# A change to a kernel

A Trainium2 kernel in Tile. Each change is traced through the code before it is run; then its result is given, and at the end why.

## The inputs

From the reference program:

~~~python
D_MODEL = 1024
BATCH = 1
SEQ = 512
DEPTH = 2
HEAD_DIM = 64
N_BRANCH = 4
BRANCH_WIDTH = D_MODEL // N_BRANCH
POOL_WINDOWS = (2, 4, 8, 16)
N_POOL_GROUPS = len(POOL_WINDOWS)
POOL_GROUP = BRANCH_WIDTH // N_POOL_GROUPS
CONV_K = 3
MOBA_HEADS = BRANCH_WIDTH // HEAD_DIM
MOBA_BLOCK = 256
MOBA_TOPK = 3
MOBA_Q_CHUNK = 64
FOX_HEADS = BRANCH_WIDTH // HEAD_DIM
FOX_Q_BLOCK = 128
D_FF = 4 * D_MODEL
ROPE_THETA = 500000.0
ROPE_DIM = HEAD_DIM // 4
ALPHA = (2 * DEPTH) ** 0.25
BETA = (8 * DEPTH) ** -0.25
LN_EPS = 1e-5
FORGET_BIAS_INIT = 2.0
IN_SPLIT_WIDTHS = (BRANCH_WIDTH,) * 10 + (FOX_HEADS, N_BRANCH * D_MODEL)
IN_WIDTH = 10 * BRANCH_WIDTH + FOX_HEADS + N_BRANCH * D_MODEL
FORGET_COL0 = 10 * BRANCH_WIDTH
kernel_name = "hybrid_parallel_pool_conv_moba_fox_block"
_drawn_inputs = setup_inputs
def setup_inputs(seed: int = 0) -> dict:
    key = jax.random.key(seed)
    ks = jax.random.split(key, 24)
    f32 = jnp.float32
    nrm = lambda k, shape, s: jax.random.normal(k, shape, f32) * s
    x = jax.random.normal(ks[0], (BATCH, SEQ, D_MODEL), f32)
    c = jax.random.normal(ks[1], (BATCH, D_MODEL), f32)
    offsets = jax.random.randint(ks[2], (BATCH, 1), 0, 1024, dtype=jnp.int32)
    positions = jnp.arange(SEQ, dtype=jnp.int32)[None, :] + offsets
    w_ada = nrm(ks[3], (DEPTH, D_MODEL, 6 * D_MODEL), D_MODEL ** -0.5)
    b_ada = nrm(ks[4], (DEPTH, 6 * D_MODEL), 0.01)
    w_in = nrm(ks[5], (DEPTH, D_MODEL, IN_WIDTH), D_MODEL ** -0.5)
    b_in_raw = nrm(ks[6], (DEPTH, IN_WIDTH), 0.01)
    forget_b = FORGET_BIAS_INIT + nrm(ks[7], (DEPTH, FOX_HEADS), 0.1)
    b_in = jnp.concatenate([b_in_raw[:, :FORGET_COL0], forget_b,
                            b_in_raw[:, FORGET_COL0 + FOX_HEADS:]], axis=-1)
    w_pool = nrm(ks[8], (DEPTH, N_POOL_GROUPS, POOL_GROUP, POOL_GROUP), POOL_GROUP ** -0.5)
    pool_scale = 1.0 + nrm(ks[9], (DEPTH, BRANCH_WIDTH), 0.02)
    conv_w = nrm(ks[10], (DEPTH, CONV_K, BRANCH_WIDTH), CONV_K ** -0.5)
    w_branch = nrm(ks[11], (DEPTH, N_BRANCH, BRANCH_WIDTH, D_MODEL), BRANCH_WIDTH ** -0.5)
    w_o = nrm(ks[12], (DEPTH, D_MODEL, D_MODEL), BETA * D_MODEL ** -0.5)
    ln1_g = 1.0 + nrm(ks[13], (DEPTH, D_MODEL), 0.02)
    ln1_b = nrm(ks[14], (DEPTH, D_MODEL), 0.02)
    w_up = nrm(ks[15], (DEPTH, D_MODEL, D_FF), D_MODEL ** -0.5)
    b_up = nrm(ks[16], (DEPTH, D_FF), 0.01)
    w_down = nrm(ks[17], (DEPTH, D_FF, D_MODEL), BETA * D_FF ** -0.5)
    ln2_g = 1.0 + nrm(ks[18], (DEPTH, D_MODEL), 0.02)
    ln2_b = nrm(ks[19], (DEPTH, D_MODEL), 0.02)
    return {"x": x, "c": c, "positions": positions, "w_ada": w_ada, "b_ada": b_ada,
            "w_in": w_in, "b_in": b_in, "w_pool": w_pool, "pool_scale": pool_scale,
            "conv_w": conv_w, "w_branch": w_branch, "w_o": w_o, "ln1_g": ln1_g, "ln1_b": ln1_b,
            "w_up": w_up, "b_up": b_up, "w_down": w_down, "ln2_g": ln2_g, "ln2_b": ln2_b}
def setup_inputs(seed=0):
    import zlib
    import numpy as np
    out = dict(_drawn_inputs(seed))
    spreads = {}
    factors = {'b_ada': 3.251, 'pool_scale': 22.263, 'b_up': 8.0}
    for name, (base, spread) in spreads.items():
        noise = np.random.default_rng([zlib.crc32(name.encode()), seed]).standard_normal(out[name].shape)
        drawn = base * np.exp(spread * noise) if base else spread * noise
        out[name] = __import__('jax').numpy.asarray(drawn.astype(out[name].dtype))
    for name, factor in factors.items():
        out[name] = (out[name] * factor).astype(out[name].dtype)
    return out
~~~

## The kernel

This version passes the check below. Parts that the changes do not touch are left out, as marked.

~~~python
from contextlib import ExitStack, nullcontext
import concourse.bass as bass
import concourse.tile as tile
from concourse import mybir
from concourse._compat import with_exitstack
F32 = mybir.dt.float32
F32R = mybir.dt.float32r
BF16 = mybir.dt.bfloat16
I32 = mybir.dt.int32
AF = mybir.ActivationFunctionType
ALU = mybir.AluOpType
AX = mybir.AxisListType
PSUM = bass.MemoryType.PSUM
P = 128
D = 1024
T = 512
NT = T // P
KD = D // P
DEPTH = 2
FF = 4096
ALPHA = (2 * DEPTH) ** 0.25
EPS = 1e-5
C_IDENT, C_ICNT, C_IW, C_INV, C_MASK, C_TRI = 0, 128, 160, 162, 163, 291
NCONST = 419
NKEPT = 163
UNITS = 25
RAW_BUFS = 2
WHL_BUFS = 4
WHB_BUFS = 2
AW_BUFS = 3
T2_BUFS = 5
T2_SLOT = 2304
W_SLOT = 2112
CP_PAD = 40
NH = 4
ATT_RATE = 1.25
ATT_RATE2 = 1.35
V_RATE = 0.75
SOON = 2
AHEAD = 200
AV_LATER = 1
ROT_FLUSH = 1
ADA_IN = 0.5
ADA_G0 = 0
ADA_GATES = 3.0
ADA_FOX = 2.4
ADA_UP = 2.2
MOD_ACT = 238
XN_ACT = 0b01
HELD_WHL = 0
IN_ORDER = 1
O_OUTER = 3
D_OUTER = 27
GROUPS = [(0, 1), (1, 1), (2, 2), (4, 2), (6, 1), (7, 1)]
START = [(t[0], int(t[1])) for t in (
    "x3 b0 p0 x0 x1 x2 L0 L1 L2 n3 A0 N3 m0 m1 B0 n2 N0 N1 c0 N2 A1 S0 t0 B1 W0 v0 S1 A2 W1 t1 v1 L3 L4 B2 M0 Q0 "
    "M1 W2 S2 A3 t2 v2 t3 B3 v3 Q1 t4 M2 W3 Q2 S3 L5 W4 M3 v4 Q3 t5 A4 B4 M4 v5 W5 S4 A5 W6 t6 Q4 M5 B5 Q5 W7 "
    "v6 S5 t7 v7 M6 R0 k0 Q6 M7 Q7").split()]
STOP = 0
PINNED = "VST"
@with_exitstack
def decoder_kernel(ctx, tc, x, c, positions, w_ada, b_ada, w_in, b_in, w_pool, pool_scale, conv_w,
                   w_branch, w_o, ln1_g, ln1_b, w_up, b_up, w_down, ln2_g, ln2_b, consts, out):
    nc = tc.nc
    G = nc.gpsimd
    pinned = set()
    class Engine:
        def __init__(self, letter, engine):
            self.letter, self.engine = letter, engine
        def __getattr__(self, name):
            f = getattr(self.engine, name)
            if self.letter not in pinned:
                return f
            def g(*args, **kwargs):
                return tc.keep_in_program_order(f(*args, **kwargs))
            return g
    V, S, TE = Engine("V", nc.vector), Engine("S", nc.scalar), Engine("T", nc.tensor)
    cp = ctx.enter_context(tc.tile_pool(name="cp", bufs=1))
    up = ctx.enter_context(tc.tile_pool(name="up", bufs=UNITS))
    wp = ctx.enter_context(tc.tile_pool(name="wp", bufs=1))
    tp = ctx.enter_context(tc.tile_pool(name="tp", bufs=T2_BUFS))
    sp = ctx.enter_context(tc.tile_pool(name="sp", bufs=6))
    cp.tile([P, CP_PAD], F32, name="pad")
    pp = ctx.enter_context(tc.tile_pool(name="pp", bufs=1, space=PSUM))
    cnt = [0]
    def nm(s):
        cnt[0] += 1
        return f"{s}_{cnt[0]}"
    def unit(shape=(P, 1024), dt=F32):
        return up.tile(list(shape), dt, tag="unit", name=nm("unit"))
    def t2(n=512, dt=F32):
        bytes_ = 2 if dt == BF16 else 4
        return tp.tile([P, T2_SLOT // bytes_], dt, tag="t2", name=nm("t2"))[:, 0:n]
    def small(n=1, tag="s1"):
        return sp.tile([P, n], F32, tag=tag, name=nm("s"))
    PB = {"mm": 3, "br": 1, "S": 2, "tr": 2}
    def bank(tag):
        return pp.tile([P, 512], F32, tag=tag, name=nm("ps_" + tag), bufs=PB[tag])
    def rd(ap):
        return ap.bitcast(F32)
    def split(hi, lo, src):
        S.copy(hi, src)
        V.tensor_tensor(lo, src, rd(hi), op=ALU.subtract)
    last_mm = [None]
    def mm3(ps, wh, wl, ah, al, first, last):
        TE.matmul(ps, wh, ah, start=first, stop=False)
        TE.matmul(ps, wh, al, start=False, stop=False)
        last_mm[0] = TE.matmul(ps, wl, ah, start=False, stop=last)
    def load(dst, src):
        ins = nc.sync.dma_start(dst, src)
        if ordered[0]:
            tc.keep_in_program_order(ins)
            ordered[1] = ins.ins.name
        else:
            tc.add_manual_dep(ins.ins, ordered[1], mybir.DependencyInfo(
                mybir.DependencyClass.NoSync, mybir.DependencyReason.DATA), reason="after the start")
        return ins
    ordered = [True, None]
    later = []
    def flush_stores():
        while later:
            G.dma_start(*later.pop(0))
    c8 = cp.tile([KD, P], F32, name="c8")
    cst = cp.tile([P, NKEPT], F32, name="cst")
    cst2 = t2()[:, 0:NCONST - NKEPT]
    S.dma_start(c8, c[0].rearrange("(r p) -> r p", p=P))
    S.dma_start(cst, consts[:, 0:NKEPT])
    aw0 = []
    for a in range(2):
        aw0.append(unit((P, 4, 2, P)))
        for q in range(2):
            S.dma_start(aw0[a][:, :, q],
                        w_ada[0, 512 * a:512 * a + 512, q * D:q * D + P].rearrange("(k p) m -> p k m", p=P))
    posi = t2(dt=I32)
    ident = cst[:, C_IDENT:C_IDENT + P]
    mhalf = cp.tile([P, 1], F32, name="mhalf")
    G.memset(mhalf, -0.5)
    uT = wp.tile([P, KD, 2, T], F32R, name="uT")
    HALF = [slice(0, 512), slice(512, 1024)]
    scol, ccol = cp.tile([P, KD], F32, name="scol"), cp.tile([P, KD], F32, name="ccol")
    ps = bank("tr")
    TE.transpose(ps[:, :KD], c8, ident[:KD, :KD])
    V.tensor_copy(ccol, ps[:, :KD])
    S.activation(scol, ccol, AF.Tanh, scale=0.5)
    V.tensor_scalar(scol, scol, 1.0, 0.5, op0=ALU.add, op1=ALU.mult)
    V.tensor_tensor(scol, scol, ccol, op=ALU.mult)
    def mean_rstd(xt, sums):
        nmean, rstd = small(), small()
        if len(sums) == 2:
            V.tensor_scalar(nmean, sums[0], sums[1], -1.0 / D, op0=ALU.add, op1=ALU.mult)
        else:
            V.tensor_scalar(nmean, sums[0], -1.0 / D, None, op0=ALU.mult)
        S.activation(t2(1024, BF16), xt, AF.Square, bias=nmean, accum_out=rstd)
        return nmean, rstd
    def finish_rstd(rstd):
        V.tensor_scalar(rstd, rstd, 1.0 / D, EPS, op0=ALU.mult, op1=ALU.add)
        G.tensor_tensor(rstd, rstd, mhalf, op=ALU.pow)
    def statistics(xt, by_act):
        if by_act:
            s0, mean, rstd = small(), small(), small()
            S.activation(t2(1024, BF16), xt, AF.Identity, scale=-1.0 / D, accum_out=s0)
            S.activation(t2(1024, BF16), xt, AF.Square, bias=s0, accum_out=rstd)
            V.tensor_scalar(mean, s0, -1.0, None, op0=ALU.mult)
            finish_rstd(rstd)
            return mean, rstd
        st, mv, rstd = small(12, "bn"), small(2, "mv"), small()
        for h in range(2):
            V.bn_stats(st[:, 6 * h:6 * h + 6], xt[:, HALF[h]])
        V.bn_aggr(mv, st.rearrange("p (a b) -> p a b", a=2))
        V.tensor_scalar(rstd, mv[:, 1:2], EPS, None, op0=ALU.add)
        G.tensor_tensor(rstd, rstd, mhalf, op=ALU.pow)
        return mv, rstd
    def normalize(xt, mv, rstd, by_act):
        if by_act:
            nb = small()
            V.tensor_scalar(nb, mv[:, 0:1], rstd, -1.0, op0=ALU.mult, op1=ALU.mult)
            S.activation(xt, xt, AF.Identity, bias=nb, scale=rstd)
        else:
            V.tensor_scalar(xt, xt, mv[:, 0:1], rstd, op0=ALU.subtract, op1=ALU.mult)
    maskb = cp.tile([P, T], BF16, name="maskb")
    tri = cp.tile([P, P], F32R, name="tri")
    ones32 = cp.tile([P, 2], F32, name="ones32")
    ones = cp.tile([P, P], F32R, name="ones")
    V.tensor_scalar(ones32, ident[:, 0:2], 0.0, 1.0, op0=ALU.mult, op1=ALU.add)
    def constants():
        V.tensor_scalar(ones, ident, 0.0, 1.0, op0=ALU.mult, op1=ALU.add)
        G.memset(maskb[:, 0:T - P], 0.0)
        V.tensor_copy(maskb[:, T - P:T], cst2[:, C_MASK - NKEPT:C_MASK - NKEPT + P])
        V.tensor_copy(tri, cst2[:, C_TRI - NKEPT:C_TRI - NKEPT + P])
    B_IN, B_GATE, B_UP, B_CONV, B_PS, B_ADA = 0, 20, 52, 84, 90, 92
    ADA_ROW = {0: B_ADA, 1: B_ADA + 8, 3: B_ADA + 16, 4: B_ADA + 24}
    cols, hgate, qbias, stage = [], [], [], []
    def bias_rows(l):
        st = unit()[:, 0:P]
        stage.append(st)
        def place(dst, src):
            if l:
                load(dst, src)
            else:
                G.dma_start(dst, src)
        def rows(dst, src, n):
            place(st[dst:dst + n, :], src.rearrange("(r p) -> r p", p=P))
        rows(B_ADA, b_ada[l, 0:2 * D], 16)
        rows(B_ADA + 16, b_ada[l, 3 * D:5 * D], 16)
        rows(B_IN, b_in[l, 0:2560], 20)
        rows(B_GATE, b_in[l, 2564:6660], 32)
        rows(B_UP, b_up[l], 32)
        place(st[B_CONV:B_CONV + 6, :], conv_w[l].rearrange("k (t p) -> (k t) p", p=P))
        rows(B_PS, pool_scale[l], 2)
    def bias_columns(l):
        st = stage[l]
        ps = bank("tr")
        n = B_ADA + 32
        TE.transpose(ps[:, :n], st[:n], ident[:n, :n])
        cl = cp.tile([P, n], F32, name=f"cols{l}")
        V.tensor_copy(cl, ps[:, :n])
        for ch in (1, 4):
            a = cl[:, ADA_ROW[ch]:ADA_ROW[ch] + KD]
            V.tensor_scalar(a, a, 1.0, None, op0=ALU.add)
        cols.append(cl)
        hg = cp.tile([P, 32], F32, name=f"hgate{l}")
        V.tensor_scalar(hg, cl[:, B_GATE:B_GATE + 32], 0.5, None, op0=ALU.mult)
        hgate.append(hg)
        qb = cp.tile([P, 18], F32, name=f"qb{l}")
        V.tensor_scalar(qb, cl[:, 0:18], 0.125, None, op0=ALU.mult)
        qbias.append(qb)
    dp = ctx.enter_context(tc.tile_pool(name="dp", bufs=1, space=bass.MemoryType.DRAM))
    xmid = dp.tile([2, T, D], F32, name="xmid")
    csd = dp.tile([P, 2, T], F32, name="csd")
    def angles():
        ang, kk = t2(), t2()
        V.tensor_copy(ang, posi)
        V.tensor_scalar(ang, ang, cst[:, C_INV:C_INV + 1], None, op0=ALU.mult)
        MAGIC = 12582912.0
        V.tensor_scalar(kk, ang, 0.15915494309189535, MAGIC, op0=ALU.mult, op1=ALU.add)
        V.tensor_scalar(kk, kk, MAGIC, None, op0=ALU.subtract)
        for part in (6.28125, 0.0019350051879882812, 3.0199159819812327e-07):
            V.scalar_tensor_tensor(ang, kk, -part, ang, op0=ALU.mult, op1=ALU.add)
        V.tensor_scalar(ang, ang, 3.1415925, -3.1415925, op0=ALU.min, op1=ALU.max)
        return ang, kk
    def rotary_tables(cossin, ang, kk):
        COS, SIN = cossin[:, 0], cossin[:, 1]
        S.activation(SIN, ang, AF.Sin)
        S.activation(kk, ang, AF.Sin, scale=0.5)
        V.tensor_tensor(kk, kk, kk, op=ALU.mult)
        V.tensor_scalar(COS, kk, -2.0, 1.0, op0=ALU.mult, op1=ALU.add)
        G.dma_start(csd, cossin)
    adac = [[None] * 6 for _ in range(DEPTH)]
    gate_row = [[None] * 6 for _ in range(DEPTH)]
    def ada_chunk(l, ch):
        acc = unit()
        gate = ch in (2, 5)
        if gate:
            G.memset(acc, 0.0)
            load(acc[0:1, :], b_ada[l:l + 1, ch * D:(ch + 1) * D])
        aws = []
        def load_next():
            h, k = divmod(len(aws), KD)
            aw = wp.tile([P, 512], F32, tag="aw", name=nm("aw"), bufs=AW_BUFS)
            c0 = ch * D + h * 512
            load(aw, w_ada[l, k * P:(k + 1) * P, c0:c0 + 512])
            aws.append(aw)
        for n in range(AW_BUFS):
            load_next()
        yield
        for n in range(2 * KD):
            h, k = divmod(n, KD)
            a = acc[:, h * 512:h * 512 + 512]
            if k == 0 and not gate:
                ins = V.tensor_scalar(a, aws[n], scol[:, 0:1], None, op0=ALU.mult)
            else:
                ins = V.scalar_tensor_tensor(a, aws[n], scol[:, k:k + 1], a, op0=ALU.mult, op1=ALU.add)
            if last_mm[0] is not None:
                tc.add_manual_dep(ins.ins, last_mm[0].ins.name, mybir.DependencyInfo(
                    mybir.DependencyClass.NoSync, mybir.DependencyReason.DATA), reason="behind the tile")
            if len(aws) < 2 * KD:
                load_next()
            yield
        hl = unit((P, 2, 512), F32R)
        up_, lo_ = slice(0, 64), slice(64, 128)
        for h in range(2):
            t = t2()[up_]
            S.copy(t, acc[lo_, HALF[h]])
            V.tensor_tensor(t, acc[up_, HALF[h]], t, op=ALU.add)
            S.copy(hl[up_, h], t)
            V.tensor_tensor(hl[lo_, h], t, rd(hl[up_, h]), op=ALU.subtract)
        yield
        if gate:
            row = unit()
            gate_row[l][ch] = row
        else:
            ac = cp.tile([P, KD], F32, name=f"ada{l}_{ch}")
            adac[l][ch] = ac
        def sums(h):
            ps = bank("br")
            TE.matmul(ps, ones, hl[:, h], start=True, stop=True)
            if gate:
                S.copy(row[:, HALF[h]], ps)
            else:
                d = t2().rearrange("p (t m) -> p t m", m=P)
                V.tensor_tensor(d, ps.rearrange("p (t m) -> p t m", m=P), ident.unsqueeze(1).broadcast_to([P, 4, P]),
                                op=ALU.mult)
                V.reduce_sum(ac[:, 4 * h:4 * h + 4], d, axis=AX.X)
                if h:
                    V.tensor_tensor(ac, ac, cols[l][:, ADA_ROW[ch]:ADA_ROW[ch] + KD], op=ALU.add)
        soon.append([0, lambda: sums(0)])
        soon.append([1, lambda: sums(1)])
    pending = []
    ada_debt = [0.0]
    def ada_step(rate=1):
        ada_debt[0] += rate
        while ada_debt[0] >= 1.0:
            ada_debt[0] -= 1.0
            while pending:
                try:
                    next(pending[0])
                    break
                except StopIteration:
                    pending.pop(0)
    def ada_flush():
        while pending:
            ada_step()
        soon_step(True)
    between = []
    soon = []
    def soon_step(all=False):
        for f in list(soon):
            f[0] -= 1
            if f[0] < 0 or all:
                soon.remove(f)
                f[1]()
    debt = [0.0]
    def between_step(rate):
        debt[0] += rate
        while debt[0] >= 1.0:
            debt[0] -= 1.0
            while between:
                try:
                    next(between[0])
                    break
                except StopIteration:
                    between.pop(0)
    def between_flush():
        while between:
            between_step(1)
    def inside(k, rate):
        if k % 4 == 0:
            ada_step(ada_rate[0] / 2)
        elif k % 4 == 2:
            between_step(rate / 2)
        elif k == 5:
            soon_step()
    def norm_tail(xt, gb, bb, ps):
        sums = [small(), small()]
        for h in range(2):
            cs = HALF[h]
            V.scalar_tensor_tensor(xt[:, cs], xt[:, cs], ALPHA, ps[h], op0=ALU.mult, op1=ALU.add,
                                   accum_out=sums[h])
        nmean, rstd = mean_rstd(xt, sums)
        t = unit()
        V.scalar_tensor_tensor(t, xt, nmean, gb, op0=ALU.add, op1=ALU.mult)
        finish_rstd(rstd)
        sums = [small(), small()]
        for h in range(2):
            cs = HALF[h]
            V.scalar_tensor_tensor(xt[:, cs], t[:, cs], rstd, bb[:, cs], op0=ALU.mult, op1=ALU.add,
                                   accum_out=sums[h])
        return sums
    def modulate(l, sc, sh, xt, sums, i):
        nmean, rstd = mean_rstd(xt, sums)
        finish_rstd(rstd)
        V.tensor_tensor(nmean, nmean, rstd, op=ALU.mult)
        xn = unit()
        for h in range(2):
            if XN_ACT >> h & 1:
                S.activation(xn[:, HALF[h]], xt[:, HALF[h]], AF.Identity, bias=nmean, scale=rstd)
            else:
                V.tensor_scalar(xn[:, HALF[h]], xt[:, HALF[h]], rstd, nmean, op0=ALU.mult, op1=ALU.add)
            ps = bank("tr")
            for j in range(4):
# ... lines 381 to 392 left out
    def slot(shape, dt, tag, bufs):
        n, size = 1, (W_SLOT if tag in ("raw", "whl") else 512)
        for d in shape:
            n *= d
        t = wp.tile([P, size], dt, tag=tag, name=nm(tag), bufs=bufs)[:, 0:n]
        if len(shape) == 2:
            return t.rearrange("p (a b) -> p a b", b=shape[1])
        return t.rearrange("p (a b c) -> p a b c", b=shape[1], c=shape[2])
    def load_raw(shape, parts, tag="raw"):
        raw = slot(shape, F32, tag, RAW_BUFS)
        for dst, src in parts:
            last_load[0] = load(dst(raw), src)
        return raw
    last_load = [None]
    def whl(shape):
        return slot(shape, F32R, "whl", WHL_BUFS)
    def kcols(w, c0, n):
        return w[:, c0:c0 + n].rearrange("(k p) m -> p k m", p=P)
    def col_weights(w, c0, n=256):
        raw = load_raw((KD, n), [(lambda r: r, kcols(w, c0, n))])
        for j in range(n // P):
            t = whl((2, KD, P))
            with tc.high_priority(AHEAD):
                split(t[:, 0], t[:, 1], raw[:, :, j * P:(j + 1) * P])
            yield t
    def project(w, tiles, evac, nh):
        heads = []
        for ci, c0 in enumerate(tiles):
            for j, t in enumerate(col_weights(w, c0)):
                idx = 2 * ci + j
                if idx < nh:
# ... lines 424 to 442 left out
    ada_rate = [0]
    def token_values(l, c0, n):
        w = w_in[l]
        raw = load_raw((KD, n), [(lambda r: r, kcols(w, c0, n))])
        th, tl = whl((KD, n)), whl((KD, n))
        split(th, tl, raw)
        v2 = [unit((P, 2, 2, 4, 64), F32R) for _ in range(2)]
        z = None
        if n > 256:
            z = small(16, "z")
            zb = small(4, "zb")
            load(zb, b_in[l:l + 1, c0 + 256:c0 + n].broadcast_to([P, n - 256]))
        for i in range(NT):
            ps = bank("mm")
            cs = slice(i * P, (i + 1) * P)
# ... lines 458 to 466 left out
    OWN = [slice(0, 64), slice(64, 128)]
    def stack_queries(src):
        q = unit((P, 2, T), F32R)
        for hh in range(2):
            own, other = OWN[hh], OWN[1 - hh]
            S.copy(q[own, hh], src[own])
            V.tensor_tensor(q[other, hh], src[own], rd(q[own, hh]), op=ALU.subtract)
        return q
# ... lines 475 to 490 left out
    def attention(qk, v2, second, ys, vbias, delay):
        def logits(pr, hh, pair):
# ... lines 493 to 502 left out
            for sps in banks:
                n = sps.shape[1]
                mxs.append(small())
                rows.append(t2()[:, :n])
                V.tensor_tensor_reduce(rows[-1], sps, maskb[:, T - n:T], -1.0, 3.0e38, ALU.add, ALU.min, mxs[-1])
            for mx, pr_ in zip(mxs, rows):
                sms.append(small())
                S.activation(pr_, pr_, AF.Exp, bias=mx, scale=-1.0, accum_out=sms[-1])
            for sm, pr_ in zip(sms, rows):
# ... lines 512 to 514 left out
        def transpose(pts, i, pr_):
            tps = bank("tr")
            for j in range(i + 1):
                TE.transpose(tps[:, j * P:(j + 1) * P], pr_[:, j * P:(j + 1) * P], ident)
            src = tps.rearrange("p (j q) -> p j q", q=P)
            n = min(i + 1, 2)
            qc = slice(i * P, (i + 1) * P)
            split(pts[0][:, 0:n, qc], pts[1][:, 0:n, qc], src[:, 0:n])
            if i > 1:
                qc = slice((i - 2) * P, (i - 1) * P)
                split(pts[2][:, 0, 0:i - 1, qc], pts[2][:, 1, 0:i - 1, qc], src[:, 2:i + 1])
        def values(pr, hh, pts):
            own, other = OWN[hh], OWN[1 - hh]
            av = bank("mm")
            for j in range(NT):
                w = v2[j // 2][:, j % 2, pr, 2 * hh:2 * hh + 2].rearrange("p b d -> p (b d)")
                for a in range(2):
                    p = pts[a][:, j, j * P:T] if j < 2 else pts[2][:, a, j - 2, (j - 2) * P:2 * P]
                    TE.matmul(av[:, j * P:T], w, p, start=j + a == 0, stop=j + a == NT)
            y = t2()
            S.copy(y[own], av[other])
            V.scalar_tensor_tensor(y[own], y[own], vbias[own, pr:pr + 1], av[own], op0=ALU.add, op1=ALU.add)
            split(ys[pr][own, 0], ys[pr][own, 1], y[own])
        todo = []
        def run():
            for f in list(todo):
                f[0] -= 1
                if f[0] < 0:
                    todo.remove(f)
                    f[1]()
        for _ in range(delay):
            yield
        for pr in range(2):
            ys[pr] = unit((P, 2, T), F32R)
            for hh in range(2):
                pts = [unit((P, 2, T), F32R) for _ in range(2)] + [unit((P, 2, 2, 2 * P), F32R)]
                for pair in ((0, 1), (2, 3)):
                    run()
                    rows = logits(pr, hh, pair)
                    for i, pr_ in rows:
                        todo.append([0, lambda pts=pts, i=i, pr_=pr_: transpose(pts, i, pr_)])
                    if pair[1] == NT - 1:
                        todo.append([AV_LATER, lambda pr=pr, hh=hh, pts=pts: values(pr, hh, pts)])
                    yield
# ... lines 559 to 562 left out
    def forget_rows(z, qk, second):
        mn, e, s, s2, acc = (small(16, "lf") for _ in range(5))
        V.tensor_scalar(mn, z, 0.0, None, op0=ALU.min)
        S.activation(e, z, AF.Abs)
        S.activation(e, e, AF.Exp, scale=-1.0)
        V.tensor_scalar(s, e, 2.0, None, op0=ALU.add)
        V.reciprocal(s, s)
        V.tensor_tensor(s, s, e, op=ALU.mult)
        V.tensor_tensor(s2, s, s, op=ALU.mult)
# ... lines 572 to 574 left out
        V.scalar_tensor_tensor(acc, acc, 1.0, s, op0=ALU.add, op1=ALU.mult)
        V.scalar_tensor_tensor(acc, acc, -2.0, mn, op0=ALU.mult, op1=ALU.add)
        before = small(16, "lf")
        G.memset(before[:, 0:4], 0.0)
        for i in range(1, NT):
            V.tensor_tensor(before[:, 4 * i:4 * i + 4], before[:, 4 * i - 4:4 * i], acc[:, 4 * i - 4:4 * i], op=ALU.add)
        parts = []
        for src in (acc, before):
            hl = [sp.tile([P, 16], F32R, tag="lh", name=nm("lh"), bufs=4) for _ in range(2)]
# ... lines 584 to 588 left out
        for a in range(4):
            TE.matmul(ps[:, 0:16], tri if a < 2 else ones, parts[a], start=a == 0, stop=a == 3)
        cum = small(16, "lf")
        V.tensor_copy(cum, ps[:, 0:16])
        ch = sp.tile([P, 16], F32R, tag="lh", name=nm("ch"), bufs=4)
        V.tensor_copy(ch, cum)
        c4 = cum.rearrange("p (i h) -> p i h", h=4)
        h4 = rd(ch).rearrange("p (i h) -> p i h", h=4)
        stg = unit((P, 2, NT, 4, 32))
        stq, stk = stg[:, 0], stg[:, 1]
        G.memset(stg, 0.0)
# ... lines 600 to 610 left out
        for a in range(2):
            ps = bank("tr")
            for i in range(NT):
                TE.transpose(ps[:, i * P:(i + 1) * P], stg[:, a, i].rearrange("p h c -> p (h c)"), ident)
            for pr in range(2):
                if a == 0:
                    second[pr] = unit((P, 2, T), F32R)
                for hh in range(2):
                    own, other = OWN[hh], OWN[1 - hh]
                    if a == 0:
                        V.tensor_copy(second[pr][own, hh], rd(qk[pr][own, hh]))
                        S.copy(second[pr][other, hh], ps[other])
                    else:
                        lo = qk[2 + pr][1]
                        r0 = other.start + 32 * pr
                        r1 = other.start + 32 * (1 - pr)
                        G.memset(rd(lo[r1:r1 + 32, hh]), 0.0)
                        S.copy(lo[r0:r0 + 32, hh], ps[r0:r0 + 32])
            yield
    def bcast(row):
        b = unit()
        load(b, row.broadcast_to([P, 1024]))
        return b
    def out_project(w, grow, nk, n_outer, act, finish, g_row, b_row, xsrc):
        accs = []
        for tags in (("tr", "tr"), ("S", "S"), ("mm", "mm"), ("mm", "br")):
            accs.append([bank(t) for t in tags])
        def block(k, i, ah, al, wh, wl, halves=(0, 1)):
            cs = slice(i * P, (i + 1) * P)
            for h in halves:
                ns = slice(h * 512, h * 512 + 512)
                mm3(accs[i][h], ah[:, cs], al[:, cs], wh[:, ns], wl[:, ns], k == 0, k == nk - 1)
        held = []
        raw = None
        rows = []
        for k in range(nk):
            if k % 2 == 0:
                raw = load_raw((2, 1024), [(lambda r: r, w[k * P:(k + 2) * P, :].rearrange("(a p) m -> p a m", p=P))])
            if k < n_outer + HELD_WHL:
                t = whl((2, 1024))
                wh, wl = t[:, 0], t[:, 1]
            else:
                wh, wl = unit(dt=F32R), unit(dt=F32R)
            V.tensor_tensor(raw[:, k % 2], raw[:, k % 2], grow, op=ALU.mult)
            split(wh, wl, raw[:, k % 2])
            ah, al = act(k)
            if k < n_outer:
                for i in range(NT):
                    block(k, i, ah, al, wh, wl)
            else:
                held.append((k, ah, al, wh, wl))
            if k == nk - 2:
                with tc.issue_after(last_load[0].ins):
                    rows += [bcast(g_row), bcast(b_row)]
                    xts = [unit() for _ in range(NT)]
                    for i in range(NT):
                        load(xts[i], xsrc[i * P:(i + 1) * P, :])
        for i in range(NT):
            with tc.issue_after(last_mm[0].ins) if i and IN_ORDER else nullcontext():
                if i < NT - 1:
                    for k, ah, al, wh, wl in held:
                        block(k, i, ah, al, wh, wl)
                else:
                    for h in range(2):
                        for k, ah, al, wh, wl in held:
                            block(k, i, ah, al, wh, wl, (h,))
            finish(i, xts[i], rows, accs[i])
    def first_projection(w, tiles, evac):
        n = 2 * len(tiles)
        banks = [bank(t) for t in ("mm", "mm", "mm", "br", "S", "S")[:n]]
        ada01 = cp.tile([P, 2, KD], F32, name="ada01")
        adac[0][0], adac[0][1] = ada01[:, 0], ada01[:, 1]
        wts = [None] * KD
        def load_ada(k0, g):
            kp = 4 // g
            aw = [unit((P, kp, 2, g * P)) for _ in range(2 * g)]
            for a, t in enumerate(aw):
                for q in range(2):
                    load(t[:, :, q], kcols(w_ada[0, kp * P * a:kp * P * (a + 1)], q * D + k0 * P, g * P))
            return aw
        def load_rows(k):
            raw = unit((P, n // 2, 256))
            a = 0
            while a < n // 2:
                b = a + 1
                while b < n // 2 and tiles[b] == tiles[b - 1] + 256:
                    b += 1
                load(raw[:, a:b].rearrange("p a m -> p (a m)"),
                     w[k * P:(k + 1) * P, tiles[a]:tiles[b - 1] + 256])
                a = b
            return raw
        def ada_first(k0, g, aw, both, part):
            kp = 4 // g
            for kk in range(4 * part, 4 * part + 4):
                src = aw[kk // kp][:, kk % kp].rearrange("p q m -> p (q m)")
                acc = both[:, kk % 2]
                if kk < 2:
                    V.tensor_scalar(acc, src, scol[:, kk:kk + 1], None, op0=ALU.mult)
                else:
                    V.scalar_tensor_tensor(acc, src, scol[:, kk:kk + 1], acc, op0=ALU.mult, op1=ALU.add)
            if part:
                V.tensor_tensor(both[:, 0], both[:, 0], both[:, 1], op=ALU.add)
        def ada_sums(k0, g, acc):
            ps = bank("tr")
            for m in range(2 * g):
                TE.matmul(ps[:, 2 * m:2 * m + 2], acc[:, m * P:(m + 1) * P], ones32, start=True, stop=True)
            V.tensor_tensor(ada01[:, :, k0:k0 + g],
                            ps[:, 0:4 * g].rearrange("p (q t a) -> p q t a", q=2, a=2)[:, :, :, 0],
                            cols[0][:, B_ADA:B_ADA + 16].rearrange("p (q k) -> p q k", q=2)[:, :, k0:k0 + g],
                            op=ALU.add)
        xT = [None] * KD
        def transpose(k):
            xT[k] = bank("tr")
            for i in range(NT):
                TE.transpose(xT[k][:, i * P:(i + 1) * P], xs[i][:, k * P:(k + 1) * P], ident)
        def prepare(k):
            ps = xT[k]
            v = t2()
            S.activation(v, ps, AF.Identity, bias=adac[0][0][:, k:k + 1], scale=adac[0][1][:, k:k + 1])
            split(uT[:, k, 0], uT[:, k, 1], v)
        def weights(k, raw):
            wts[k] = whl((2, n // 2, 256))
            split(wts[k][:, 0], wts[k][:, 1], raw)
        def products(k, part):
            for m in range(n // 2 * part, n // 2 * (part + 1)):
                ms = slice((m % 2) * P, (m % 2) * P + P)
                mm3(banks[m], wts[k][:, 0, m // 2, ms], wts[k][:, 1, m // 2, ms], uT[:, k, 0], uT[:, k, 1],
                    k == 0, k == KD - 1)
        raws, aws, accs = [None] * KD, [aw0], []
        def loads(gi):
            k0, g = GROUPS[gi]
            if gi:
                aws.append(load_ada(k0, g))
            for k in range(k0, k0 + g):
                raws[k] = load_rows(k)
        def first(gi, part):
            if not part:
                accs.append(unit((P, 2, 2 * GROUPS[gi][1] * P)))
            ada_first(*GROUPS[gi], aws[gi], accs[gi], part)
        def load_x(i):
            load(xs[i], x[0, i * P:(i + 1) * P, :])
        xs = [unit() for _ in range(NT)]
        stats = [None] * NT
        pinned.update(PINNED)
        for step in START:
            f, i = step
            if f == "x":
                load_x(i)
            elif f == "L":
                loads(i)
            elif f == "n":
                stats[i] = statistics(xs[i], False)
            elif f == "m":
                stats[i] = statistics(xs[i], True)
            elif f in "ND":
                normalize(xs[i], *stats[i], f == "N")
            elif f in "AB":
                first(i, f == "B")
            elif f == "S":
                ada_sums(*GROUPS[i], accs[i][:, 0])
            elif f == "b":
                bias_rows(0)
            elif f == "c":
                bias_columns(0)
            elif f == "p":
                G.dma_start(posi, positions.broadcast_to([P, T]))
                G.dma_start(cst2, consts[:, NKEPT:NCONST])
            elif f == "k":
                constants()
            elif f == "t":
                transpose(i)
            elif f == "v":
                prepare(i)
            elif f == "W":
                weights(i, raws[i])
            elif f in "MQ":
                products(i, f == "Q")
            elif f == "R":
                angs = angles()
        if STOP:
            return
        ordered[0] = False
        pinned.clear()
        for m in (0, 1, 2, 3, 4, 5):
            evac(m, banks[m])
        rotary_tables(cossin(), *angs)
    for l in range(DEPTH):
        pending += [ada_chunk(l, ch) for ch in (2, 3, 4)]
        qk = [None] * 4
        qf2 = [None] * 2
        def rotary_evac(idx, ps):
            scale = 0.125 if idx < 2 else 1.0
            b = (qbias[l] if idx < 2 else cols[l])[:, 8 + idx:9 + idx]
            if idx % 2 == 0:
                qf2[idx // 2] = unit((P, 2, T))
            S.activation(qf2[idx // 2][:, idx % 2], ps, AF.Identity, bias=b, scale=scale)
        SWAP = [p ^ 8 if p < 16 else p for p in range(32)]
        def rotate():
            COS, SIN = cs_[0][:, 0], cs_[0][:, 1]
            for idx in (0, 2, 1, 3):
                qf = qf2[idx // 2][:, idx % 2]
                a = t2()
                V.stream_shuffle(a, qf, SWAP)
                V.tensor_tensor(qf, qf, COS, op=ALU.mult)
                V.tensor_tensor(a, a, SIN, op=ALU.mult)
                V.tensor_tensor(qf, qf, a, op=ALU.add)
                if idx < 2:
                    qk[idx] = stack_queries(qf)
                else:
                    qk[idx] = stack_keys(qf)
                yield
        fqk = [None] * 4
        def fox_evac(idx, ps):
            if idx < 2:
                qf = t2()
                S.activation(qf, ps, AF.Identity, bias=qbias[l][:, 14 + idx:15 + idx], scale=0.125)
                fqk[idx] = stack_queries(qf)
            else:
                fqk[idx] = stack_keys(ps, cl[:, 14 + idx:15 + idx])
        def first_evac(idx, ps):
            if idx < 4:
                rotary_evac(idx, ps)
            else:
                fox_evac(idx - 4, ps)
        cs_ = []
        def cossin():
            cs_.append(unit((P, 2, T)))
            return cs_[0]
        if l:
            load(cossin(), csd)
        if l == 0:
            first_projection(w_in[l], [1024, 1280, 1792], first_evac)
            if STOP:
                return
            bias_rows(1)
            bias_columns(1)
        else:
            project(w_in[l], [1024, 1280, 1792], first_evac, NH)
        wpool = [unit((P, 2, P)), unit((P, 2, 2, P), F32R)]
        G.memset(wpool[0], 0.0)
        for g in range(4):
            hp = slice(64 * (g % 2), 64 * (g % 2) + 64)
            load(wpool[0][hp, g // 2, hp], w_pool[l, g])
        between.append(rotate())
        v2, _ = token_values(l, 1536, 256)
        if ROT_FLUSH:
            between_flush()
        split(wpool[1][:, 0], wpool[1][:, 1], wpool[0])
        y_moba, y_fox = [None, None], [None, None]
        between.append(attention(qk, v2, None, y_moba, cols[l][:, 12:14], 3))
        cl = cols[l]
        y_pool = [None, None]
        def pool_evac(idx, ps):
            pe = t2(528)
            G.memset(pe[:, 0:16], 0.0)
            pv = pe[:, 16:528]
            S.activation(pv, ps, AF.Identity, bias=cl[:, idx:idx + 1])
            cur, w = pe, 1
            sums = {}
            for lvl in range(4 if idx else 2):
                nxt = t2(528)
                if lvl < 3:
                    G.memset(nxt[:, 0:16], 0.0)
                V.tensor_tensor(nxt[:, 16:528], cur[:, 16:528], cur[:, 16 - w:528 - w], op=ALU.add)
                cur, w = nxt, 2 * w
                sums[w] = nxt
            pooled = t2()
            for g in range(2):
                hp = slice(64 * g, 64 * g + 64)
                s = sums[(2, 4, 8, 16)[2 * idx + g]]
                V.scalar_tensor_tensor(pooled[hp, :], s[hp, 16:528], cst[hp, C_IW + idx:C_IW + idx + 1],
                                       pe[hp, 16:528], op0=ALU.mult, op1=ALU.subtract)
                V.tensor_tensor(pooled[hp, 0:16], s[hp, 16:32],
                                cst[hp, C_ICNT + 16 * idx:C_ICNT + 16 * idx + 16], op=ALU.mult)
                V.tensor_tensor(pooled[hp, 0:16], pooled[hp, 0:16], pe[hp, 16:32], op=ALU.subtract)
            ph = unit((P, 2, T), F32R)
            split(ph[:, 0], ph[:, 1], pooled)
            def mix():
                yp = bank("br")
                mm3(yp, wpool[1][:, 0, idx], wpool[1][:, 1, idx], ph[:, 0], ph[:, 1], True, True)
                y = unit((P, 2, T), F32R)
                sc = cl[:, B_PS + idx:B_PS + idx + 1]
                S.activation(y[:, 0], yp, AF.Identity, scale=sc)
                V.scalar_tensor_tensor(y[:, 1], yp, sc, rd(y[:, 0]), op0=ALU.mult, op1=ALU.subtract)
                y_pool[idx] = y
            soon.append([SOON, mix])
        ada_rate[0] = ADA_IN
        ada_rate[0] = ADA_IN
        y_conv = [None, None]
        cc, zz = [None, None], [None, None]
        def conv_evac(idx, ps):
            kind, t = idx // 2, idx % 2
            if kind == 0:
                if t == 0:
                    cc2 = unit((P, 2, T))
                    cc[0], cc[1] = cc2[:, 0], cc2[:, 1]
                S.activation(cc[t], ps, AF.Identity, bias=cl[:, 4 + t:5 + t])
            elif kind == 1:
                v = t2(528)
                G.memset(v[:, 14:16], 0.0)
                V.scalar_tensor_tensor(v[:, 16:528], ps, cl[:, 6 + t:7 + t], cc[t], op0=ALU.add, op1=ALU.mult)
                z = t2()
                wc = [cl[:, B_CONV + 2 * j + t:B_CONV + 2 * j + t + 1] for j in range(3)]
# ... lines 914 to 923 left out
        def mixers_evac(idx, ps):
            if idx < 2:
                conv_evac(idx, ps)
            elif idx < 4:
                pool_evac(idx - 2, ps)
            else:
                conv_evac(idx - 2, ps)
# ... lines 931 to 934 left out
        def gates(n, ys):
            for dp in range(4):
# ... lines 937 to 939 left out
                for j in range(2):
# ... lines 941 to 944 left out
                    tb = wp.tile([P, 2, 2, P], F32R, tag="whb", name=nm("whb"), bufs=WHB_BUFS)
# ... lines 946 to 983 left out
        pending += [ada_chunk(l, 5)] + ([ada_chunk(l + 1, 0), ada_chunk(l + 1, 1)] if l + 1 < DEPTH else [])
        def finish1(i, xt, rows, ps):
            st = norm_tail(xt, *rows, ps)
            later.append((xmid[0, i * P:(i + 1) * P, :], xt))
            modulate(l, 4, 3, xt, st, i)
        out_project(w_o[l], gate_row[l][2], KD, O_OUTER, lambda k: (mhl[k][:, 0], mhl[k][:, 1]), finish1,
                    ln1_g[l:l + 1, :], ln1_b[l:l + 1, :], x[0] if l == 0 else xmid[1])
        hts = [unit((P, 2, T)) for _ in range(FF // P // 2)]
        def up_evac(idx, ps):
            r = t2()
            S.activation(r, ps, AF.Relu, bias=cl[:, B_UP + idx:B_UP + idx + 1])
            S.activation(hts[idx // 2][:, idx % 2], r, AF.Square)
# ... lines 996 to 998 left out
        def h_hl(k):
            t = unit((P, 2, T), F32R)
            split(t[:, 0], t[:, 1], hts[k // 2][:, k % 2])
            return t[:, 0], t[:, 1]
        def finish2(i, xt, rows, ps):
            last = l + 1 == DEPTH
            st = norm_tail(xt, *rows, ps)
            if last:
                for h in range(2):
                    nc.sync.dma_start(out[0, i * P:(i + 1) * P, HALF[h]], xt[:, HALF[h]])
            else:
                later.append((xmid[1][i * P:(i + 1) * P, :], xt))
                modulate(l + 1, 1, 0, xt, st, i)
        out_project(w_down[l], gate_row[l][5], FF // P, D_OUTER, h_hl, finish2,
                    ln2_g[l:l + 1, :], ln2_b[l:l + 1, :], xmid[0])
_INS = ["x", "c", "positions", "w_ada", "b_ada", "w_in", "b_in", "w_pool", "pool_scale", "conv_w",
# ... lines 1015 to 1033 left out
def kernel(**inputs):
# ... lines 1035 to 1039 left out
    for name in _INS:
        a = np.ascontiguousarray(inputs[name])
        arrays[f"in_{name}_dram"] = a
        args.append(nc.dram_tensor(f"in_{name}_dram", a.shape, mybir.dt.from_np(a.dtype), kind="ExternalInput").ap())
    cst = _constants()
    arrays["in_consts_dram"] = cst
    args.append(nc.dram_tensor("in_consts_dram", cst.shape, F32, kind="ExternalInput").ap())
    args.append(nc.dram_tensor("out_0_dram", (1, T, D), F32, kind="ExternalOutput").ap())
# ... lines 1048 to 1052 left out
~~~

## The check

Each version is built for the chip and then run in the instruction-level simulator with its race detector on. The run must end, and the outputs must be finite and agree with the reference within bounds. A version can fail by a data race, a semaphore race, a deadlock, NaN or inf, wrong values, a read of memory that it has not written, or a refusal by the build. The simulator fills memory that was never written with NaN and refuses most reads of bytes that still belong to an earlier tile. Tile gives a tile its slot at its first write; tiles of one tag take their slots in the order in which the code first writes them, while other ready work may be reordered; a deadlock over slots is found when the kernel is built.

## Change 1, to the kernel above

~~~diff
--- before.py
+++ after.py
@@ -53,7 +53,7 @@
 D_OUTER = 27
 GROUPS = [(0, 1), (1, 1), (2, 2), (4, 2), (6, 1), (7, 1)]
 START = [(t[0], int(t[1])) for t in (
-    "x3 b0 p0 x0 x1 x2 L0 L1 L2 n3 A0 N3 m0 m1 B0 n2 N0 N1 c0 N2 A1 S0 t0 B1 W0 v0 S1 A2 W1 t1 v1 L3 L4 B2 M0 Q0 "
+    "b0 p0 x2 L0 L1 L2 n3 A0 B0 e3 m0 e0 n2 m1 e1 N3 N0 N1 e2 c0 N2 A1 S0 t0 B1 W0 v0 S1 A2 W1 t1 v1 L3 L4 B2 M0 Q0 "
     "M1 W2 S2 A3 t2 v2 t3 B3 v3 Q1 t4 M2 W3 Q2 S3 L5 W4 M3 v4 Q3 t5 A4 B4 M4 v5 W5 S4 A5 W6 t6 Q4 M5 B5 Q5 W7 "
     "v6 S5 t7 v7 M6 R0 k0 Q6 M7 Q7").split()]
 STOP = 0
@@ -125,12 +125,15 @@
     cst2 = t2()[:, 0:NCONST - NKEPT]
     S.dma_start(c8, c[0].rearrange("(r p) -> r p", p=P))
     S.dma_start(cst, consts[:, 0:NKEPT])
-    aw0 = []
+    aw0, xs = [], [unit() for _ in range(NT)]
     for a in range(2):
         aw0.append(unit((P, 4, 2, P)))
         for q in range(2):
-            S.dma_start(aw0[a][:, :, q],
-                        w_ada[0, 512 * a:512 * a + 512, q * D:q * D + P].rearrange("(k p) m -> p k m", p=P))
+            tc.keep_in_program_order(nc.sync.dma_start(
+                aw0[a][:, :, q],
+                w_ada[0, 512 * a:512 * a + 512, q * D:q * D + P].rearrange("(k p) m -> p k m", p=P)))
+    for i in (3, 0, 1):
+        S.dma_start(xs[i], x[0, i * P:(i + 1) * P, :])
     posi = t2(dt=I32)
     ident = cst[:, C_IDENT:C_IDENT + P]
     mhalf = cp.tile([P, 1], F32, name="mhalf")
@@ -170,10 +173,12 @@
         V.tensor_scalar(rstd, mv[:, 1:2], EPS, None, op0=ALU.add)
         G.tensor_tensor(rstd, rstd, mhalf, op=ALU.pow)
         return mv, rstd
-    def normalize(xt, mv, rstd, by_act):
+    def negated_mean(mv, rstd):
+        nb = small()
+        V.tensor_scalar(nb, mv[:, 0:1], rstd, -1.0, op0=ALU.mult, op1=ALU.mult)
+        return nb
+    def normalize(xt, mv, rstd, nb, by_act):
         if by_act:
-            nb = small()
-            V.tensor_scalar(nb, mv[:, 0:1], rstd, -1.0, op0=ALU.mult, op1=ALU.mult)
             S.activation(xt, xt, AF.Identity, bias=nb, scale=rstd)
         else:
             V.tensor_scalar(xt, xt, mv[:, 0:1], rstd, op0=ALU.subtract, op1=ALU.mult)
@@ -749,7 +754,6 @@
             ada_first(*GROUPS[gi], aws[gi], accs[gi], part)
         def load_x(i):
             load(xs[i], x[0, i * P:(i + 1) * P, :])
-        xs = [unit() for _ in range(NT)]
         stats = [None] * NT
         pinned.update(PINNED)
         for step in START:
@@ -775,6 +779,8 @@
             elif f == "p":
                 G.dma_start(posi, positions.broadcast_to([P, T]))
                 G.dma_start(cst2, consts[:, NKEPT:NCONST])
+            elif f == "e":
+                stats[i] = stats[i] + (negated_mean(*stats[i]),)
             elif f == "k":
                 constants()
             elif f == "t":
~~~

### Trace

1. The diff, in order.
- `START`: `x3 x0 x1` are dropped and `x2` stays. `B0` moves up directly behind `A0`. New steps `e3 e0 e1 e2` appear. `N3` moves from before `m0` to after `e1`, and `n2` moves before `m1`.
- Preamble: `xs` (four `unit` tiles) is created here. The four `aw0` loads move from `S.dma_start` to `nc.sync.dma_start` with `keep_in_program_order`. `xs[3]`, `xs[0]`, `xs[1]` load through `S.dma_start`.
- `negated_mean` holds the `nb` small (tag `s1`, pool `sp`, `bufs=6`), and `normalize` takes `nb` as an argument.
- `xs = [unit() ...]` inside `first_projection` is removed.
- Step `e` appends `nb` to `stats[i]`.

2. Names and arity. `statistics` returns a pair, and `e` makes it a triple. `normalize(xs[i], *stats[i], f == "N")` then passes xt, mv, rstd, nb, by_act, which is five arguments for five parameters. Does every `N` have its `e` before it? The order is e3, e0, e1, then N3 N0 N1, then e2, c0, N2. Each `e` also follows its `n` or `m`: n3<e3, m0<e0, m1<e1, n2<e2. This closes. `xs` is read in the nested function as a closure over the outer name, and nothing printed in `first_projection` rebinds it.

3. Who writes `xs`? Tiles 3, 0 and 1 are written by the three preamble DMAs with `x[0, i*P:(i+1)*P, :]`, shape [128, 1024], into `unit()` tiles of 1024 fp32. Tile 2 is written by `x2` through `load`. All four are written before `n3`, `m0`, `n2`, `m1` read them. The DMAs sit on different queues. The Trainium skill says that only the full semaphore count means the data has landed, and that issue order on a queue does not. Here the readers depend on the tiles themselves, so each gets its own wait. Closed.

4. The `aw0` loads. `aw0[a][:, :, q]` is [128, 4, 128] on both sides, as before. SP is a legal issuing engine. `ordered[1]` is set by the first `load` and read only once `ordered[0]` is False. Closed.

5. `unit` slots. First writes in code order: aw0 (2), xs3, xs0, xs1, the bias stage, xs2, which is 7. L0 adds 1 raw, L1 adds 2 + 1, and L2 adds 4 + 2, giving 17. `A0` adds one accumulator, giving 18 of 25. `B0` is the last reader of `aw0[1]`, and it now comes earlier, so that slot frees sooner. The live set before `L3` holds the same tiles as before. No new pressure here.

6. `s1` slots. `small()` with n=1 uses tag `s1`, and `sp` has `bufs=6`. The `e` steps and the late `N3` lengthen lifetimes. Can six slots carry the new sequence? V, S and T are pinned by `pinned.update(PINNED)` before the loop, so each keeps its program order.

7. The old order serves as a calibration. n3: rstd3 (1). N3: nb3 (2), and both are free after N3's ACTIVATE. m0: s0, rstd0, mean0 (3), then s0 frees after the mean (2). m1: s0', rstd1, mean1 (5), then s0' frees (4). n2: rstd2 (5). N0: nb0 (6), after which mean0, rstd0 and nb0 free. N1 and N2 stay below that. The peak is exactly 6, which agrees with a passing build.

8. The new order, by first write.
- n3: rstd3. Live {rstd3} = 1. Its last reader is N3.
- A0, B0: no small.
- e3: nb3, last reader N3. Live 2.
- m0: s0 (Identity accum) 3, rstd0 (Square accum) 4, mean0 (vector) 5. s0 is last read by the mean instruction or the Square, so live is then {rstd3, nb3, rstd0, mean0} = 4.
- e0: nb0, 5. mean0's last instruction reader is this one, because `normalize` with `by_act` true reads only `nb` and `rstd`. Live {rstd3, nb3, rstd0, nb0} = 4.
- n2: rstd2, 5. It is read by e2 and N2. `st` and `mv` use tags `bn` and `mv`, so they do not count.
- m1: s0' from `S.activation(..., AF.Identity, ..., accum_out=s0)`, 6. All six slots are now held.
- m1 next: `S.activation(t2(1024, BF16), xt, AF.Square, bias=s0, accum_out=rstd)` first-writes rstd1 and needs a seventh slot.

9. Can any of the six free before that Square?
- rstd3 and nb3 are read by N3's `S.activation(xt, xt, AF.Identity, bias=nb, scale=rstd)`. N3 stands after `m1 e1` in `START`, so it follows the Square in the pinned ScalarE order.
- rstd0 and nb0 wait for N0, later on the same engine.
- rstd2 waits for e2 and N2, later still.
- s0' is read as `bias` by the Square itself, and by the mean behind it.
None can free. The Square waits for a slot, and every release waits for the Square or for something behind it.

10. Could reordering escape? One way out would be for rstd1 to take its slot before rstd2. Tiles of one tag are first written in code order, and rstd2's write (`V.tensor_scalar(rstd, mv[:, 1:2], EPS, ...)` of n2) precedes m1. Another would be running N3 early, but `S` is pinned. GpSimd is not pinned, but its `pow` only rewrites rstd tiles that exist already. No escape is found.

11. Remaining places. `c0` still runs before S0. `p0` writes posi and cst2 well before R0 and k0. PSUM tags and banks are untouched. The `mv` tag holds at most two tiles of six. Nothing else fails.

12. Weighing. The `s1` cycle is certain on every schedule: seven tiles are needed at once where there are six slots, with both consumer and producer on pinned ScalarE. It should surface as a slot deadlock while the kernel is being built, before any value is computed. No lines left out touch these start steps. The forecast is a deadlock.

Verdict before the run: it deadlocks (chance of passing: 4 in 100).

### Result

The version deadlocked.

~~~text
DeadlockException: Deadlock detected!
Tile s_43_203 (needed by I-207, InstActivation from kernel.py::75) is waiting for a slot of tag 's1' of pool 'sp' (bufs=6); all of that tag's slots are held by s_29_163, s_31_179, s_34_183, s_37_191, s_40_195, s_41_201.
If the tiles on a line above must be live at the same time, raise bufs= for their tag or give some of them another tag.
  line 1054, in kernel: with tile.TileContext(nc) as tc:
~~~

## Trying a fix

Steps 8 and 9 found this fault: `s_43_203` is rstd1, and `s_29`, `s_31`, `s_34`, `s_37`, `s_40`, `s_41` are rstd3, nb3, rstd0, nb0, rstd2 and s0'. Keeping `START` requires two tiles per `m` and none per `e`, because mean1 would need another slot while s0' lives.

~~~diff
--- before.py
+++ after.py
@@ -161,10 +161,10 @@
     def statistics(xt, by_act):
         if by_act:
-            s0, mean, rstd = small(), small(), small()
+            s0, rstd = small(), small()
             S.activation(t2(1024, BF16), xt, AF.Identity, scale=-1.0 / D, accum_out=s0)
             S.activation(t2(1024, BF16), xt, AF.Square, bias=s0, accum_out=rstd)
-            V.tensor_scalar(mean, s0, -1.0, None, op0=ALU.mult)
+            V.tensor_scalar(s0, s0, -1.0, None, op0=ALU.mult)
             finish_rstd(rstd)
-            return mean, rstd
+            return s0, rstd
         st, mv, rstd = small(12, "bn"), small(2, "mv"), small()
         for h in range(2):
@@ -175,6 +175,6 @@
         return mv, rstd
     def negated_mean(mv, rstd):
-        nb = small()
-        V.tensor_scalar(nb, mv[:, 0:1], rstd, -1.0, op0=ALU.mult, op1=ALU.mult)
+        nb = mv[:, 0:1]
+        V.tensor_scalar(nb, nb, rstd, -1.0, op0=ALU.mult, op1=ALU.mult)
         return nb
     def normalize(xt, mv, rstd, nb, by_act):
~~~

`s1` now holds rstd3, then s0 and rstd0, then rstd2, then s0' and rstd1: exactly six, and no seventh is asked for before N3. No space is added. The in-place mean waits for the Square that reads `s0`, which `finish_rstd` behind it needed anyway. `START` has no `D` step, so nothing reads the overwritten mean. The remaining risk is a later deadlock that this one hid. Chance of passing: 88 in 100.

The patched version passed the check.

The pass confirms that six `s1` slots now carry the start; the patched version was not run on a chip. The patch cures the fault and keeps the new order. Neither hunk was tested alone. "requires two tiles per `m` and none per `e`" is false: raising `bufs` or giving some of the tiles another tag would also remove this wait, if SBUF has room for the added slots. The patch gives up the unnegated mean, which a `D` step behind an `e` would read; `START` has none.

## Why change 1 failed

The rules come from the text under "The check" and the code: slots are given at first write and in code order within a tag, and `pinned.update(PINNED)` fixes the order on ScalarE and VectorE. A holder whose last reader stands behind the waiting instruction there cannot free its slot. The old order also used `small()` for all of these tiles, but `N3` ran before `m0`, so its pair was freed and the peak was six.

On a chip. The build stops while the instructions are being ordered, so no program exists and nothing reaches a chip.

The trace in hindsight. The forecast was right. Steps 8 and 9 decided it, and they hold. Recounted, the old peak of six in step 7 and the 18 of 25 units in step 5 both hold. The result settles step 10's doubt whether reordering could escape: it could not. The pass of the patched version agrees with step 11, which expected no other fault in the start.

To carry over. When a change to a pinned order moves a tile's last reader later or a first write earlier, recount the live tiles of their shared tag at each first write, and check whether any holder can be released before the instruction that needs the next slot.
